# Block-inverse merge levels repacked: two chunks per 128x128 transpose and product, with new bank halves, event counts and a zeroed operand

A Trainium2 kernel in raw Bass, reviewed for correctness before it was run.

## The reference

~~~python
import jax, jax.numpy as jnp
from jax import lax
import numpy as np
D_MODEL = 1024
BATCH = 1
SEQ = 1024
DEPTH = 2
N_MIXERS = 2
EPS = 1e-6
A_HEADS = 8
A_HEAD_DIM = D_MODEL // A_HEADS
A_KEY_DIM = A_HEADS * A_HEAD_DIM
A_VAL_DIM = A_HEADS * A_HEAD_DIM
A_QKV_DIM = 2 * A_KEY_DIM + A_VAL_DIM
A_IN_DIM = A_QKV_DIM + A_VAL_DIM + 2 * A_HEADS
CONV_WIDTH = 4
CHUNK = 64
B_HEADS = 8
B_HEAD_DIM = D_MODEL // B_HEADS
B_WIDTH = B_HEADS * B_HEAD_DIM
B_IN_DIM = 4 * B_WIDTH
Q_BLOCK = 128
N_A_LAYERS = (DEPTH + 1) // 2
N_B_LAYERS = DEPTH // 2
kernel_name = 'hybrid_gated_deltanet_stick_breaking'
def rmsnorm(x, w):
    xf = x.astype(jnp.float32)
    y = xf * lax.rsqrt(jnp.mean(xf * xf, axis=-1, keepdims=True) + EPS) * w.astype(jnp.float32)
    return y.astype(x.dtype)
def l2norm(x):
    xf = x.astype(jnp.float32)
    return xf * lax.rsqrt(jnp.sum(xf * xf, axis=-1, keepdims=True) + EPS)
def causal_depthwise_conv(x, w):
    K, C = w.shape
    return lax.conv_general_dilated(
        x, w[:, None, :].astype(x.dtype), window_strides=(1,), padding=[(K - 1, 0)],
        dimension_numbers=('NWC', 'WIO', 'NWC'), feature_group_count=C)
def chunk_gated_delta_rule(q, k, v, g, beta):
    Bsz, T, H, Dk = q.shape
    Dv = v.shape[-1]
    N = T // CHUNK
    def to_chunks(a):
        a = a.reshape((Bsz, N, CHUNK, H) + a.shape[3:])
        return jnp.moveaxis(a, 3, 2)
    q, k, v, g, beta = map(to_chunks, (q, k, v, g, beta))
    g = jnp.cumsum(g, axis=-1)
    idx = jnp.arange(CHUNK)
    causal = idx[:, None] >= idx[None, :]
    strict = idx[:, None] > idx[None, :]
    decay = jnp.exp(jnp.where(causal, g[..., :, None] - g[..., None, :], -jnp.inf))
    kb = k * beta[..., None]
    vb = v * beta[..., None]
    lower = jnp.where(strict, jnp.einsum('bnhik,bnhjk->bnhij', kb, k) * decay, 0.0)
    tri = lower + jnp.eye(CHUNK, dtype=jnp.float32)
    rhs = jnp.concatenate([vb, kb * jnp.exp(g)[..., None]], axis=-1)
    sol = lax.linalg.triangular_solve(tri, rhs, left_side=True, lower=True)
    u = sol[..., :Dv]
    w = sol[..., Dv:]
    attn_intra = jnp.einsum('bnhik,bnhjk->bnhij', q, k) * decay
    q_g = q * jnp.exp(g)[..., None]
    k_tail = k * jnp.exp(g[..., -1:] - g)[..., None]
    g_last = jnp.exp(g[..., -1])
    xs = tuple(jnp.moveaxis(a, 1, 0) for a in (u, w, attn_intra, q_g, k_tail, g_last))
    def step(S, inp):
        u_i, w_i, a_i, qg_i, kt_i, gl_i = inp
        v_new = u_i - jnp.einsum('bhck,bhkv->bhcv', w_i, S)
        o_i = jnp.einsum('bhck,bhkv->bhcv', qg_i, S) + jnp.einsum('bhij,bhjv->bhiv', a_i, v_new)
        S = S * gl_i[..., None, None] + jnp.einsum('bhck,bhcv->bhkv', kt_i, v_new)
        return S, o_i
    S0 = jnp.zeros((Bsz, H, Dk, Dv), jnp.float32)
    _, o = lax.scan(step, S0, xs)
    return o.transpose(1, 0, 3, 2, 4).reshape(Bsz, T, H, Dv)
def gated_deltanet_branch(h, w_in, conv_w, a_log, dt_bias, o_norm, w_out):
    Bsz, T, _ = h.shape
    proj = h @ w_in
    qkv, z, b_logit, a_logit = jnp.split(
        proj, [A_QKV_DIM, A_QKV_DIM + A_VAL_DIM, A_QKV_DIM + A_VAL_DIM + A_HEADS], axis=-1)
    qkv = jax.nn.silu(causal_depthwise_conv(qkv, conv_w))
    q, k, v = jnp.split(qkv, [A_KEY_DIM, 2 * A_KEY_DIM], axis=-1)
    q = l2norm(q.reshape(Bsz, T, A_HEADS, A_HEAD_DIM)) * (A_HEAD_DIM ** -0.5)
    k = l2norm(k.reshape(Bsz, T, A_HEADS, A_HEAD_DIM))
    v = v.reshape(Bsz, T, A_HEADS, A_HEAD_DIM).astype(jnp.float32)
    beta = jax.nn.sigmoid(b_logit.astype(jnp.float32))
    g = -jnp.exp(a_log.astype(jnp.float32)) * jax.nn.softplus(
        a_logit.astype(jnp.float32) + dt_bias.astype(jnp.float32))
    o = chunk_gated_delta_rule(q, k, v, g, beta)
    o = rmsnorm(o, o_norm) * jax.nn.silu(z.reshape(Bsz, T, A_HEADS, A_HEAD_DIM).astype(jnp.float32))
    return o.reshape(Bsz, T, A_VAL_DIM).astype(h.dtype) @ w_out
def stick_breaking_branch(h, w_in, w_out):
    Bsz, T, _ = h.shape
    proj = h @ w_in
    q, k, v, gate = jnp.split(proj, 4, axis=-1)
    def heads(t):
        return t.reshape(Bsz, T, B_HEADS, B_HEAD_DIM).transpose(0, 2, 1, 3)
    q, k, v = heads(q), heads(k), heads(v)
    nb = T // Q_BLOCK
    q_blocks = q.reshape(Bsz, B_HEADS, nb, Q_BLOCK, B_HEAD_DIM).transpose(2, 0, 1, 3, 4)
    key_pos = jnp.arange(T)
    scale = B_HEAD_DIM ** -0.5
    def block(args):
        q_blk, start = args
        qpos = start + jnp.arange(Q_BLOCK)
        mask = key_pos[None, :] < qpos[:, None]
        z = jnp.einsum('bhqd,bhsd->bhqs', q_blk, k).astype(jnp.float32) * scale
        log_1m = jnp.where(mask, jax.nn.log_sigmoid(-z), 0.0)
        tail = lax.cumsum(log_1m, axis=3, reverse=True) - log_1m
        A = jnp.where(mask, jnp.exp(jax.nn.log_sigmoid(z) + tail), 0.0)
        return jnp.einsum('bhqs,bhsd->bhqd', A.astype(v.dtype), v)
    o = lax.map(block, (q_blocks, jnp.arange(nb) * Q_BLOCK))
    o = o.transpose(1, 0, 3, 2, 4).reshape(Bsz, T, B_WIDTH)
    return (o * jax.nn.silu(gate)) @ w_out
def setup_inputs(seed: int = 0) -> dict:
    key = jax.random.key(seed)
    ks = jax.random.split(key, 14)
    f32 = jnp.float32
    x = jax.random.normal(ks[0], (BATCH, SEQ, D_MODEL), f32)
    norm_w = 1.0 + 0.02 * jax.random.normal(ks[1], (DEPTH, D_MODEL), f32)
    a_w_in = jax.random.normal(ks[2], (N_A_LAYERS, D_MODEL, A_IN_DIM), f32) * D_MODEL ** -0.5
    a_conv_w = jax.random.normal(ks[3], (N_A_LAYERS, CONV_WIDTH, A_QKV_DIM), f32) * CONV_WIDTH ** -0.5
    a_a_log = jnp.log(jax.random.uniform(ks[4], (N_A_LAYERS, A_HEADS), f32, 1.0, 16.0))
    dt = jnp.exp(jax.random.uniform(ks[5], (N_A_LAYERS, A_HEADS), f32, np.log(1e-3), np.log(1e-1)))
    a_dt_bias = dt + jnp.log(-jnp.expm1(-dt))
    a_o_norm = 1.0 + 0.02 * jax.random.normal(ks[6], (N_A_LAYERS, A_HEAD_DIM), f32)
    a_w_out = jax.random.normal(ks[7], (N_A_LAYERS, A_VAL_DIM, D_MODEL), f32) * A_VAL_DIM ** -0.5
    b_w_in = jax.random.normal(ks[8], (N_B_LAYERS, D_MODEL, B_IN_DIM), f32) * D_MODEL ** -0.5
    b_w_out = jax.random.normal(ks[9], (N_B_LAYERS, B_WIDTH, D_MODEL), f32) * B_WIDTH ** -0.5
    final_norm_w = 1.0 + 0.02 * jax.random.normal(ks[10], (D_MODEL,), f32)
    return {'x': x, 'norm_w': norm_w, 'a_w_in': a_w_in, 'a_conv_w': a_conv_w, 'a_a_log': a_a_log,
            'a_dt_bias': a_dt_bias, 'a_o_norm': a_o_norm, 'a_w_out': a_w_out,
            'b_w_in': b_w_in, 'b_w_out': b_w_out, 'final_norm_w': final_norm_w}
def reference(x, norm_w, a_w_in, a_conv_w, a_a_log, a_dt_bias, a_o_norm, a_w_out, b_w_in, b_w_out, final_norm_w):
    h = x
    for i in range(DEPTH):
        u = rmsnorm(h, norm_w[i])
        j = i // N_MIXERS
        if i % N_MIXERS == 0:
            h = h + gated_deltanet_branch(u, a_w_in[j], a_conv_w[j], a_a_log[j], a_dt_bias[j],
                                          a_o_norm[j], a_w_out[j])
        else:
            h = h + stick_breaking_branch(u, b_w_in[j], b_w_out[j])
    return rmsnorm(h, final_norm_w)
_drawn_inputs = setup_inputs
def setup_inputs(seed=0):
    import zlib
    import numpy as np
    out = dict(_drawn_inputs(seed))
    spreads = {}
    factors = {}
    for name, (base, spread) in spreads.items():
        noise = np.random.default_rng([zlib.crc32(name.encode()), seed]).standard_normal(out[name].shape)
        drawn = base * np.exp(spread * noise) if base else spread * noise
        out[name] = __import__('jax').numpy.asarray(drawn.astype(out[name].dtype))
    for name, factor in factors.items():
        out[name] = (out[name] * factor).astype(out[name].dtype)
    return out
~~~

## The kernel before

This version passed the check below.

Parts that the change does not touch are left out, as marked.

~~~python
from contextlib import ExitStack
from math import log
import concourse.bass as bass
from concourse import mybir
ALU = mybir.AluOpType
ACT = mybir.ActivationFunctionType
F32 = mybir.dt.float32
F32R = mybir.dt.float32r
P = 128
D = 1024
T = 1024
KB = D // P
NC = T // P
H = 8
HALF = 512
MMS = 3 * KB
EPS = 1e-6
SMALL = 16
BLOCKS = P // SMALL
FIRST_LEVEL = 4
LEVELS = 4
SIDE = P // 2
BIG = 1e30
LN_EXP = "natural_log_exp_and_others"
SLOTS = 3 * NC
ROWS_AT = 7
LEVEL_AT = (None, 14, 17, 20)
TAPS_AT = {0: (8, 9), 1: (10, 11), 13: (0,), 14: (1, 2), 16: (3,), 17: (4, 5), 19: (6, 7)}
SLOT_FILL = (6, 9, 10, 8, 2, 8, 10, 11, 11, 11, 11, 11, 10, 8, 6, 6, 8, 6, 6, 8, 6, 6, 6, 8)
FILL_FIRST = (8, 8, 8, 7, 3, 7, 8, 9, 9, 9, 9, 8, 6, 5) + (4,) * 10
FILL_6 = (6, 9, 10, 8, 2, 8, 10, 9, 9, 9, 8, 8) + (6,) * 7 + (8, 6, 6, 6, 3)
FILL_7 = (10,) + (9,) * 23
HI_AT, LO_AT = (16, 4), (17, 13)
LO_AT_LAST = 5
EARLY = 6
HOME = 5
LATE_AT = {(6, 18): (6, 0), (7, 5): (6, 1), (7, 17): (7, 0)}
STEP_FILL = ((12, 23), (10, 15), (9, 13), (8, 11), (0, 15), (0, 12), (0, 2), (15, 23))
FIRST_FILL = 6
ORDER = ("p1", "p6", "p2", "p7", "p5", "p4", "p3")
SECOND_BANK = ("p6", "p7", "p4")
STARTS = ("p1", "p6", "p5")
BY_ACT, BY_DVE = ("p1", "p2"), ("p6", "p7", "p5", "p4", "p3")
PAIRS = 2 * H
RING = 4
# ... lines 46 to 50 left out
def build(nc, x, norm_w, a_w_in, a_conv_w, a_a_log, a_dt_bias, a_o_norm, a_w_out,
          b_w_in, b_w_out, final_norm_w, out):
    V, A, G, PE = nc.vector, nc.scalar, nc.gpsimd, nc.tensor
    resid = nc.dram_tensor("resid", (2, KB, P, T), F32).ap()
    o_rows = nc.dram_tensor("o_rows", (EARLY, P, 2, T), F32).ap()
    b_rows = nc.dram_tensor("b_rows", (H - 1, P, 2, T), F32).ap()
# ... lines 57 to 62 left out
    with ExitStack() as ctx:
        def sb(name, shape, dt=F32, stack=ctx):
            return stack.enter_context(nc.sbuf_tensor(name, shape, dt))
        def sem(name):
            return ctx.enter_context(nc.semaphore(name))
        psum = ctx.enter_context(nc.psum_tensor("psum", [P, 8, HALF], F32))
# ... lines 69 to 90 left out
        NORM_COL, ONORM_COL = 96, 120
# ... lines 92 to 233 left out
        rs_ready = sig("rs_ready", 2)
        norm_done = sig("norm_done", 2)
        args_ready = sig("args_ready", 3)
        dec_ready = sig("dec_ready", 3)
        dec_mask = sig("dec_mask", 1)
        gram_ready = sig("gram_ready", 4)
        gram_done = sig("gram_done", 4)
        qg_done = sig("qg_done", 1)
        tok_ready = sig("tok_ready", 4)
        tok_done = sig("tok_done", 4)
        lb_done = [sig(f"lb_done{g}", LEVELS) for g in range(2)]
        small_in, row_done = sig("small_in", 3), sig("row_done", SMALL - 1)
        terms_done, small_done = sig("terms_done", SMALL - 1), sig("small_done", SMALL - 1)
        t0_done = [sig(f"t0_done{g}", 1) for g in range(2)]
        INV_MM = 3 * LEVELS - 3
        INV_EV = 3 * LEVELS - 4
        inv_mm = [sig(f"inv_mm{g}", INV_MM) for g in range(2)]
        inv_ev = [sig(f"inv_ev{g}", INV_EV) for g in range(2)]
        inv_up = [sig(f"inv_up{g}", LEVELS - 1) for g in range(2)]
        small_const = sem("small_const")
        ks_ready = sig("ks_ready", NC - 1)
        rhs_done = sig("rhs_done", NC - 1)
        vn_ready = sig("vn_ready", NC)
        vn_done = sig("vn_done", NC)
        su_ready = sig("su_ready", NC - 1)
        state_done = sig("state_done", NC - 1)
        o_ready = sig("o_ready", 2)
        osq_done = sig("osq_done", 2)
        o_copied = sig("o_copied", 2)
        osum_ready = sig("osum_ready", 2)
        oln_done = sig("oln_done", 2)
        ors_ready = sig("ors_ready", 2)
        on_done = sig("on_done", 2)
        og_done = sig("og_done", 2)
        bqk_done = sig("bqk_done", 4)
        gn_done = sig("gn_done", 1)
# ... lines 270 to 291 left out
        B_COLS = (0, D, 3 * D, 2 * D)
        SEQ = ["gate"] + [(part, h) for h in range(2) for part in "qkv"]
# ... lines 294 to 296 left out
        TAIL = [("out", cb) for cb in range(KB)] + [("again", cb) for cb in range(2, KB)]
        SEQ += TAIL
        NUMBER = {key: n for n, key in enumerate(SEQ)}
        FIRST, FREED = {}, {}
# ... lines 301 to 307 left out
        LAST_GROUP = FIRST["last", 0]
# ... lines 309 to 345 left out
        def split_hi(key):
# ... lines 347 to 352 left out
            elif n >= 2:
                A.wait_ge(proj_ready, FREED[SEQ[n - 2]])
            A.activation(hi_tiles(key), raw_tiles(key), ACT.Copy).then_inc(hi_done, 1)
        def split_lo(key):
            G.wait_ge(hi_done, NUMBER[key] + 1)
# ... lines 358 to 361 left out
        BY_K = ("gate", ("early", 0), ("out", 0))
        def products(key, first, last):
            n, by_k, ks = NUMBER[key], key in BY_K, heads_of(key)
            for m in range(first, last):
# ... lines 366 to 403 left out
        GROUP = 3 * KB // 2
        PAIR = 7 * GROUP
        FACTORS = 4 + 7 * (PAIRS - 1)
# ... lines 407 to 432 left out
        def factor_hi(f):
# ... lines 434 to 436 left out
            else:
# ... lines 438 to 441 left out
                A.wait_ge(pair_ready, 3 if f < 6 else 4 if f < 8 else f - RING + 1)
            A.activation(ring(w_hi, f), left(f), ACT.Copy).then_inc(s_hi, 1)
        def factor_sums(p):
            raw = raw_of(p)
# ... lines 446 to 458 left out
        LO_DVE = [(name, j) for name in ("p1", "p2", "b12", "p3", "p6") for j in range(KB // 2)]
        LO_POOL = [(name, j) for name in ("p5", "p7", "p4") for j in range(KB // 2)]
        HALF_KB = KB // 2
        T_ORDER = [("p5", j) for j in range(HALF_KB)] + [(name, j) for j in range(HALF_KB) for name in ("p7", "p6", "p4")]
        HI_ORDER = [(name, j) for name in ("p1", "p2") for j in range(HALF_KB)] + \
            [("b12", 0)] + [(name, j + (name == "b12")) for j in range(HALF_KB - 1) for name in ("b12", "p5")] + \
            [("p5", HALF_KB - 1)] + [("p3", j) for j in range(HALF_KB)] + \
            [(name, j) for j in range(HALF_KB) for name in ("p6", "p7")] + [("p4", j) for j in range(HALF_KB)]
        def plain_products(first, last):
            for m in range(first, last):
                g, k, part = m // MMS, m % MMS // 3, m % 3
# ... lines 470 to 481 left out
                if k == KB - 1 and part == 2:
                    mm.then_inc(pair_ready, 1)
        def pair_products(p, first, last):
            for m in range(first, last):
                g, j, part = m // GROUP, m % GROUP // 3, m % 3
# ... lines 487 to 521 left out
        SECOND_BANKS = (3, 5)
        OUT_AT = ((0, 1), (1, 3), (3, 5), (5, 6), (6, 7), (7, 7), (7, 7), (7, 7))
        SECOND_AT = {3: ((0, 2), (0, 0)), 4: ((2, 4), (0, 0)), 5: ((4, 6), (0, 1)), 6: ((6, 7), (1, 2)), 7: ((7, 7), (2, 4))}
        FIRST_HALVES = ((("out", 0), 1), (("out", 1), 1), (("out", 0), 0), (("out", 1), 0))
        def second_block(half, first, last):
            if first == 0 and last > 0:
                PE.wait_ge(lo_done, NUMBER["out", 1] + 1)
# ... lines 529 to 535 left out
        QUARTERS = [slice(HALF + i * 2 * P, HALF + (i + 1) * 2 * P) for i in range(2)]
        FIN_BEHIND = {TAIL[9 + n]: n for n in range(4)}
        def in_all(fill):
            return [sum(fill[:s + 1]) for s in range(len(fill))]
        FILLS = {-1: ([(part, 1) for part in "qkv"], 0, in_all(FILL_FIRST))}
        for t in range(H - 2):
            FILLS[t] = ([("z", t)] + [(part, t + 2) for part in "qkv"], 0, in_all(SLOT_FILL))
        ENDING = [("z", H - 2), ("z", H - 1)] + [("early", cb) for cb in range(KB)]
# ... lines 544 to 549 left out
        PACKED_AFTER = 4
        def fill(t, s, skip=0, stop=None):
# ... lines 552 to 555 left out
            for key in blocks:
                size = 6 * heads_of(key)
                lo, hi = max(first, 0), min(last, size)
                if lo < hi:
                    products(key, lo, hi)
                first, last = first - size, last - size
        def ended(t, s):
            blocks, first, last = fill_range(t, s)
            ends = []
            for key in blocks:
                size = 6 * heads_of(key)
                for half, end in enumerate((size - 3 if key in BY_K else size // 2, size)):
                    if first < end <= last:
                        ends.append((key, half))
                first, last = first - size, last - size
            return ends
        def blocks_ended(t, s):
            return [key for key, half in ended(t, s) if half == 1]
        def corners(n):
            return psum[0:SIDE, n, 0:4 * SIDE].rearrange("p (i c) -> p i c", i=4)
        def columns(view, l, side):
            return view.rearrange("p n (b t s) -> p n b t s", t=2, s=SMALL << (l - 1))[:, :, :, side]
        def packed(view, l):
            return view.rearrange("p n (b s) -> p n b s", s=SMALL << (l - 1))
        def changed_rows(l):
            return P - (SMALL << (l - 1))
        def half_range(half):
            return slice(half * HALF, (half + 1) * HALF)
        STEP_AT = [sum(sum(STEP_FILL, ())[:n]) for n in range(2 * NC + 1)]
        class Fill:
            def __init__(self, run, unit):
                self.run, self.unit, self.done = run, unit, 0
            def to(self, products_before):
                while self.run is not None and self.done + self.unit <= products_before:
                    self.run(self.done // self.unit)
                    self.done += self.unit
        Q_BLOCKS = list(range(NC - 1, -1, -1))
        GROUPS = [(s, g) for s in range(NC) for g in range((Q_BLOCKS[s] + 4) // 4)]
        def group_size(s, g):
            return min(4, Q_BLOCKS[s] + 1 - 4 * g)
        def half_of(tensor, half):
            return tensor[:, 4 * half:4 * half + 4, :]
        def bank(n, blocks=4):
# ... lines 599 to 601 left out
        ACT_HOME = (2, 5)
# ... lines 603 to 606 left out
        FIN_BANKS = (2, 4, 6, 2, 4, 6, 0, 2)
        gate_bank = banks(2).rearrange("p (n c) -> p n c", n=NC)
        CONSTS_A = 11 + 3 * LEVELS
        GATE_RAW = 5
        @block.sync
        def _(sp):
# ... lines 613 to 615 left out
            sp.dma_start(rows[NORM_COL:NORM_COL + 2 * KB, :], norm_w.rearrange("l (b c) -> (l b) c", c=P)
                         ).then_inc(par_in, 16)
            sp.dma_start(rows[ONORM_COL:ONORM_COL + 1, :], a_o_norm).then_inc(par_in, 16)
            for cb in range(KB):
                c = slice(cb * P, (cb + 1) * P)
# ... lines 621 to 736 left out
        def _(pool):
            def select(view, base, channel, pattern, op, fill, n):
                pool.wait_ge(consts, n)
                G.affine_select(out=view, in_=view, compare_op=op, fill=fill, base=base,
                                pattern=pattern, channel_multiplier=channel).then_inc(consts, 1)
            G.memset(ident[:, :], 0.0).then_inc(consts, 1)
            select(ident[:, :], 0, 1, [[-1, P]], ALU.not_equal, 1.0, 1)
            def add_squares(rnd, cb):
                sq_done.wait(pool, rnd, cb + 1)
                if cb >= 2:
                    acc_done.wait(pool, rnd, cb - 1)
                G.tensor_tensor(acc[:, :], acc[:, :], sq[:, cb % 2], ALU.add).then_inc(acc_done.handle, 1)
            n = 2
# ... lines 750 to 755 left out
            def blocks_of(view, size, odd, n):
# ... lines 757 to 759 left out
                select(view, (2 * size if odd else size) - 1, -1,
                       [[(2 if odd else 1) * size, pairs]] + [[0, m] for m in view.shape[2:]], ALU.is_ge, 0.0, n + 1)
            def levels(first, last, n):
                for l in range(first, last):
                    size = 1 << (l + FIRST_LEVEL - 1)
# ... lines 765 to 785 left out
            assert n == CONSTS_A
            pool.wait_ge(consts, CONSTS_A)
            pool.wait_ge(consts_d, 2)
            G.tensor_copy(after[:, :], after_f).then_inc(masks_done, 1)
            G.tensor_copy(ones_r[:, :], ones[:, :]).then_inc(masks_done, 1)
            def decay_sums(h, n):
                if n == 0 and h > 0:
                    for g in range(2):
                        inv_mm[g].wait(pool, h - 1, INV_MM)
                G.tensor_tensor(sumT[:, n], upto[:, :].unsqueeze(1).broadcast_to((P, NC, P)),
                                g_parts[:, n].bitcast(F32)[:, h, :].unsqueeze(2).broadcast_to((P, NC, P)),
                                ALU.mult).then_inc(sum_in.handle, 1)
            def level_mask(h, l, g):
                if l == 0:
                    gram_done.wait(pool, h, 2 * g + 1)
                elif l == 1:
                    small_in.wait(pool, h, 1)
                else:
                    inv_mm[g].wait(pool, h, 3 * (l - 1) - 1)
                if l == 0:
                    G.tensor_tensor(Lb[:, g], half_of(dec, g), level[:, l:l + 1].broadcast_to((P, 4, P)), ALU.mult
                                    ).then_inc(lb_done[g].handle, 1)
                else:
                    mask = columns(level[:, l:l + 1], l, 0)
                    G.tensor_tensor(packed(Lb[:, g, :, 0:SIDE], l), columns(half_of(dec, g), l, 0),
                                    mask.broadcast_to((P, 4, *mask.shape[2:])), ALU.mult
                                    ).then_inc(lb_done[g].handle, 1)
            def prepare(h, s):
                if s == 3:
                    args_ready.wait(pool, h, 3)
                    dT = decT[:, h % 2]
                    G.tensor_tensor(dT, dT, upto[:, :].unsqueeze(1).broadcast_to((P, NC, P)), ALU.mult
                                    ).then_inc(dec_mask.handle, 1)
                for l, at in enumerate((5, 6, LEVEL_AT[1] + 1, LEVEL_AT[2] + 1)):
                    if s == at:
                        for g in range(2):
                            level_mask(h, l, g)
                if s >= SLOTS - 2 and h + 1 < H:
                    decay_sums(h + 1, s - (SLOTS - 2))
            split_lo(("k", 0))
            split_lo(("v", 0))
            pool.wait_ge(gate_dve, GATE_RAW + 1)
            for n in range(2):
                decay_sums(0, n)
            split_lo(("q", 1))
            split_lo(("k", 1))
            for t in range(-1, H):
                for s in range(SLOTS):
                    if t + 1 < H:
                        prepare(t + 1, s)
                    if (t, s) == (H - 2, 13):
                        t0_done[1].wait(pool, H - 1, 1)
                        split_lo(("early", 1))
                    for key in blocks_ended(t, s):
                        if after_next(key)[0] != "out" and key != ("z", H - 1):
                            split_lo(after_next(key))
            def add_b_squares():
                for cb in range(1, KB):
                    pool.wait_ge(b_sq, cb + 1)
                    if cb > 1:
                        pool.wait_ge(b_acc, cb - 1)
                    r = half_range(0)
                    G.tensor_tensor(acc[:, r], acc[:, r], sq[:, cb % 2, r], ALU.add).then_inc(b_acc, 1)
            def input_lo(name, first=0, last=HALF_KB):
                for j in range(first, last):
                    pool.wait_ge(ub_hi, HI_ORDER.index((name, j)) + 1)
                    src = b12[:, j] if name == "p4" else right(o_raw, t_raw, name, j)
                    G.tensor_tensor(right(u_lo, t_lo, name, j), src, right(u_hi, t_hi, name, j).bitcast(F32),
# ... lines 854 to 871 left out
            def scale_gate(h):
                p = 2 * h + 1
                if h == 0:
                    pool.wait_ge(nrs_done, 2)
                pool.wait_ge(pair_act, 2 * p + 4)
                pool.wait_ge(pair_dve, 5 * p)
                G.tensor_tensor(b_raw[:, 2], b_raw[:, 2], rsb[:, :], ALU.mult).then_inc(gn_done.handle, 1)
            factor_sums(2)
# ... lines 880 to 893 left out
        def _(act):
# ... lines 895 to 899 left out
            def input_hi(name, j):
# ... lines 901 to 910 left out
                else:
                    act.wait_ge(t_made, T_ORDER.index((name, j)) + 1)
                    if name == "p4":
                        src = b12[:, j]
                        act.wait_ge(pair_ready, 4)
                A.activation(dst, src, ACT.Copy, scale=scale).then_inc(ub_hi, 1)
            def scaled_b12(j):
                A.activation(b12[:, j], xT(j)[:, half_range(1)], ACT.Copy,
# ... lines 919 to 939 left out
            def output_upper(h, part_no):
                t = half_range(1 - part_no)
                bo_done.wait(act, h, part_no + 1)
                A.activation(o_part[:, 1, t], o_row[:, 0, t], ACT.Copy).then_inc(bo_hi, 1)
            def take(key, half, dst):
                act.wait_ge(proj_ready, FIRST[key] + half + 1)
                A.activation(dst, psum[:, half], ACT.Copy).then_inc(proj_taken, 1)
            A.preload_act_table_set(LN_EXP)
            act.wait_ge(cols_done, 1)
            for cb in range(KB):
                u_upper(cb)
                square(0, cb)
                if cb in ACT_HOME:
                    A.activation(xT(cb), turned(cb), ACT.Copy).then_inc(xt_act, 1)
                if cb == 0:
                    split_hi("gate")
# ... lines 956 to 974 left out
            act.wait_ge(gate_dve, GATE_RAW)
            A.activation(g_parts[:, 0], graw[:, :, :], ACT.Copy).then_inc(graw_hi, 1)
            act.wait_ge(gate_pe, 4)
            gsum = [psum[:, 4, 64 * i:64 * i + 64].rearrange("p (h n) -> p h n", h=H) for i in range(3)]
# ... lines 979 to 982 left out
            def square_kq(h, n):
                if h > 0:
                    for g in range(2):
                        if n == 0:
                            lb_done[g].wait(act, h - 1, LEVELS)
                        else:
                            inv_mm[g].wait(act, h - 1, INV_MM)
                silu_kq.wait(act, h, turn_of(h, n) + 1)
                A.activation(sq_kq[n], conv[:, 1 - n], ACT.Square).then_inc(sq_ready.handle, 1)
                sq_ready.wait(act, h, turn_of(h, n) + 1)
                A.activation(sq_hi[:, n], sq_kq[n], ACT.Copy).then_inc(sq_hi_done.handle, 1)
                if turn_of(h, n) == 1:
                    A.preload_act_table_set(LN_EXP)
# ... lines 996 to 1025 left out
            def stored_hi(t, half):
# ... lines 1027 to 1029 left out
                elif t > 0:
                    act.wait_ge(o_out[1], 16 * t)
                A.activation(o_part_a[:, 0], o_gated[:, :], ACT.Copy).then_inc(oa_hi, 1)
            def recur(t, s):
                n = s // 3
                if s % 3 == 1:
                    vn_ready.wait(act, t, n + 1)
                    A.activation(v_new[:, :], psum[:, 2, P:2 * P], ACT.Copy).then_inc(vn_done.handle, 1)
                if s == 12:
                    square_o(t, 0)
# ... lines 1040 to 1043 left out
            def prepare(h, s):
# ... lines 1045 to 1052 left out
                        ln_done.wait(act, h, n + 1)
                        A.activation(rs_kq[n], rs_kq[n], ACT.Exp, scale=-0.5,
                                     bias=(0.0, q_scale[:, 0:1])[n]).then_inc(rs_ready.handle, 1)
                if s == 2:
                    for n, (dst, bk) in enumerate(((flat(decT[:, c]), 6), (eg, 4))):
                        args_ready.wait(act, h, n + 1)
                        A.activation(dst, banks(bk), ACT.Exp).then_inc(dec_ready.handle, 1)
                if s == 3:
                    norm_done.wait(act, h, 1)
                    args_ready.wait(act, h, 3)
                    A.activation(flat(dec), banks(4), ACT.Copy).then_inc(dec_ready.handle, 1)
                if s == LEVEL_AT[1] - 1:
                    qg_done.wait(act, h, 1)
                for l in range(1, LEVELS):
                    if s == LEVEL_AT[l] - 1:
                        if l < LEVELS - 1:
                            for g in range(2):
                                if l == 1:
                                    t0_done[g].wait(act, h, 1)
                                else:
                                    inv_up[g].wait(act, h, l - 1)
                                A.activation(packed(inv_first[:, g], l), columns(half_of(invT[:, h % 2], g), l, 0),
                                             ACT.Copy).then_inc(inv_ev[g].handle, 1)
                        for g in range(2):
                            inv_mm[g].wait(act, h, 3 * l - 2)
                            if l < LEVELS - 1:
                                A.activation(inv[0:SIDE, g], psum[0:SIDE, 4 + 2 * g].rearrange("p (i c) -> p i c", i=4),
                                             ACT.Copy).then_inc(inv_ev[g].handle, 1)
                            else:
                                A.activation(inv[0:SIDE, g, :, 0:SIDE], corners(4 + 2 * g), ACT.Copy
                                             ).then_inc(inv_ev[g].handle, 1)
                    if s == LEVEL_AT[l]:
                        for g in range(2):
                            inv_mm[g].wait(act, h, 3 * l - 1)
                            A.activation(Xs[0:SIDE, g, :, 0:SIDE], corners(4 + 2 * g), ACT.Copy
                                         ).then_inc(inv_ev[g].handle, 1)
            split_hi(("v", 0))
            split_hi(("q", 1))
            for n in (1, 0):
                silu_conv(0, 1 - n)
                square_kq(0, n)
            split_hi(("k", 1))
            for t in range(-1, H):
                for s in range(SLOTS):
                    if s == 0 and t >= 1:
                        norm_scale(t - 1, 1)
                    if t >= 0:
                        recur(t, s)
                    if t + 1 < H:
                        prepare(t + 1, s)
                    if s == 7:
# ... lines 1104 to 1142 left out
            def take_plain(g):
                act.wait_ge(pair_ready, g + 1)
                A.activation(b_raw[:, g % 2, half_range(g // 2)], psum[:, g % 2], ACT.Copy).then_inc(pair_act, 1)
            def take_pair(p, name):
                first = 0 if p % 2 == 0 else 2
                n, dst = (1, b_raw[:, first + 1]) if name == "p1" else (2, b_raw[:, first])
                act.wait_ge(pair_ready, place(p, name) + 1)
                if p >= 2:
# ... lines 1151 to 1154 left out
                    else:
                        bg_done.wait(act, p // 2 - 1, 1)
                A.activation(dst[:, half_range(0)], pair_bank(p, name), ACT.Copy).then_inc(pair_act, 1)
            def ended_pair(f):
                p, name = (f - 4) // 7 + 1, ORDER[(f - 4) % 7]
# ... lines 1160 to 1201 left out
            def last_upper(part_no):
                t = half_range(1 - part_no)
                bo_done.wait(act, H - 1, part_no + 1)
                A.activation(u_hi[:, H - 1, t], o_raw[:, H - 1, t], ACT.Copy).then_inc(u_hi_done, 1)
            def attend(h, follow):
                fill = Fill(None if not follow else lambda e: ended_pair(14 * h + 11 + e), GROUP)
# ... lines 1208 to 1265 left out
        def _(dve):
# ... lines 1267 to 1331 left out
            def rms_by_tokens(rnd):
                dve.wait_ge(rst_ready, rnd + 1)
                V.tensor_copy(rs_tok[:, :], psum[:, 5, 0:NC]).then_inc(rst_done, 1)
            V.memset(rows[:, :], 0.0).then_inc(consts_d, 1)
            V.memset(ones[:, :], 1.0).then_inc(consts_d, 1)
            V.memset(q_scale[:, :], -0.5 * log(P)).then_inc(consts_d, 1)
# ... lines 1338 to 1481 left out
            def gram(h, half):
# ... lines 1483 to 1485 left out
                for i in range(4):
                    n = 4 * half + i
                    L = V.scalar_tensor_tensor(out=dec[:, n, :], in0=psum[:, (6, 4)[half], i * P:(i + 1) * P],
# ... lines 1489 to 1502 left out
            def small_blocks(h):
# ... lines 1504 to 1506 left out
                V.tensor_reduce(small_L[:, :, :], flat4(Lb).rearrange("p (n b c) -> p n c b", n=NC, b=BLOCKS),
                                axis=mybir.AxisListType.X, op=ALU.add).then_inc(small_in.handle, 1)
                V.tensor_copy(small_T[:, :, :], own).then_inc(small_in.handle, 1)
                small_in.wait(dve, h, 1)
                V.tensor_tensor(small_L[:, :, :], own, small_L[:, :, :], ALU.subtract).then_inc(small_in.handle, 1)
            def broadcast_row(h, r):
                small_in.wait(dve, h, 3)
                V.stream_shuffle(row_L[:, r % 2, :, 0:r + 1], small_L[:, :, 0:r + 1],
                                 [SMALL * (i // SMALL) + r for i in range(32)]).then_inc(row_done.handle, 1)
            def solve_row(h, r):
                row_done.wait(dve, h, r)
# ... lines 1518 to 1526 left out
            def prepare(h, s):
# ... lines 1528 to 1535 left out
                if s == 5:
                    dec_ready.wait(dve, h, 2)
                    V.tensor_tensor(flat(qT[:, c]), flat(qT[:, c]), eg, ALU.mult).then_inc(qg_done.handle, 1)
                if s == 6:
                    small_blocks(h)
# ... lines 1541 to 1544 left out
                if s == 12:
                    small_done.wait(dve, h, SMALL - 1)
                    for g in range(2):
                        V.tensor_tensor(half_of(invT[:, c], g).rearrange("p n (b r) -> p n b r", b=BLOCKS),
                                        small_T[:, 4 * g:4 * g + 4, :].unsqueeze(2).broadcast_to((P, 4, BLOCKS, SMALL)),
                                        own_block[:, :].unsqueeze(1).unsqueeze(3).broadcast_to((P, 4, BLOCKS, SMALL)),
                                        ALU.mult).then_inc(t0_done[g].handle, 1)
                    tokens(h, 0)
                for l in range(1, LEVELS):
                    if s == LEVEL_AT[l] + 1:
                        for g in range(2):
# ... lines 1556 to 1559 left out
                            V.tensor_tensor(joined, joined, packed(change, l), ALU.subtract
                                            ).then_inc(inv_up[g].handle, 1)
                if s == 22:
                    tokens(h, 1)
# ... lines 1564 to 1643 left out
            def mask(h, s):
                qb = Q_BLOCKS[s]
                diag = banks(2 + 2 * (s % 2))[:, qb * P:(qb + 1) * P]
                sc_ready.wait(dve, h, s + 1)
                V.tensor_tensor(diag, diag, causal[:, :], ALU.min).then_inc(mask_done.handle, 1)
            def softplus_sum(h, s):
                w, slot, bk = (Q_BLOCKS[s] + 1) * P, s % 2, 2 + 2 * (s % 2)
# ... lines 1651 to 1805 left out
        def _(pe):
# ... lines 1807 to 1829 left out
            pe.wait_ge(par_in, 48)
            PE.transpose(psum[:, 0, 0:P], rows[:, :], ident[:, :]).then_inc(cols_ready, 1)
            pe.wait_ge(cols_done, 1)
            for cb in range(KB):
# ... lines 1834 to 1873 left out
            def recur(t, s):
# ... lines 1875 to 1880 left out
                if s % 3 == 1:
                    if n == 0:
                        for g in range(2):
                            inv_up[g].wait(pe, t, LEVELS - 1)
                        tok_done.wait(pe, t, 4)
                        if t > 0:
# ... lines 1887 to 1889 left out
                    PE.matmul(psum[:, 2, P:2 * P], invT[:, c, n, :], rhs[:, :] if n > 0 else v_beta[:, 0, :],
                              start=True, stop=True).then_inc(vn_ready.handle, 1)
                    if n == 4:
                        osq_done.wait(pe, t, 1)
                        o_copied.wait(pe, t, 1)
                    if n > 0:
                        PE.matmul(psum[:, 3, quarter], state[:, n % 2], qT[:, c, n, :], start=True, stop=False)
                if s % 3 == 2:
                    vn_done.wait(pe, t, n + 1)
                    if n < NC - 1:
                        PE.matmul(psum[:, 2, 2 * P:3 * P], k_tail[:, n, :], v_new[:, :], start=True, stop=True
                                  ).then_inc(su_ready.handle, 1)
                    if n == 0 and t > 0:
                        osq_done.wait(pe, t - 1, 2)
                        o_copied.wait(pe, t - 1, 2)
                    mm = PE.matmul(psum[:, 3, quarter], v_new[:, :], decT[:, c, n, :], start=n == 0, stop=True)
                    if n % 4 == 3:
                        mm.then_inc(o_ready.handle, 1)
            def turn(h, s):
                l, c = LEVEL_AT.index(s + 1), h % 2
                for g in range(2):
                    if l < LEVELS - 1:
                        inv_ev[g].wait(pe, h, 3 * l - 2)
                    else:
                        inv_up[g].wait(pe, h, l - 1)
                    for i in range(4):
                        if l < LEVELS - 1:
                            mm = PE.transpose(psum[0:SIDE, 4 + 2 * g, i * P:(i + 1) * P], inv_first[:, g, i], ident[:, :])
                        else:
                            mm = PE.transpose(corners(4 + 2 * g)[:, i], invT[0:SIDE, c, 4 * g + i, 0:SIDE],
                                              ident[0:SIDE, 0:SIDE])
                    mm.then_inc(inv_mm[g].handle, 1)
            def prepare(h, s, t):
                c = h % 2
                if s == 0:
                    if h > 0:
                        tok_done.wait(pe, h - 1, 4)
                        for g in range(2):
                            inv_up[g].wait(pe, h - 1, LEVELS - 1)
                    for n in range(2):
                        if n == 1 and t >= 1:
                            sum_squares_o(t - 1, 1)
                        sq_lo_done.wait(pe, h, n + 1 if h > 0 else 2)
                        for half in range(2):
                            for i, part in enumerate((sq_hi[:, n], sq_lo[n][:, :])):
                                mm = PE.matmul(psum[:, 4 + 2 * n + half], ones_r[:, :], part[:, half_range(half)],
# ... lines 1936 to 1962 left out
                if s in (12, 22):
                    half = 0 if s == 12 else 1
                    gram_done.wait(pe, h, 4)
                    silu_v.wait(pe, h, 1)
                    for n, src in enumerate((flat(kT[:, c]), conv[:, 2])):
                        for i in range(4):
                            blk = 4 * half + i
                            mm = PE.transpose(psum[:, ((5, 7), (4, 6))[half][n], i * P:(i + 1) * P],
                                              src[:, blk * P:(blk + 1) * P], ident[:, :])
                        mm.then_inc(tok_ready.handle, 1)
                if s == LEVEL_AT[LEVELS - 1] - 1:
                    turn(h, s)
                for l in range(1, LEVELS):
                    if s == LEVEL_AT[l]:
                        for g in range(2):
                            lb_done[g].wait(pe, h, l + 1)
                            inv_ev[g].wait(pe, h, min(3 * l - 1, INV_EV - 1))
                            for i in range(4):
                                second = columns(invT[:, c, 4 * g + i:4 * g + i + 1], l, 1)[:, 0]
                                mm = PE.matmul(corners(4 + 2 * g)[:, i], Lb[:, g, i, 0:SIDE], second,
                                               start=True, stop=True)
                            mm.then_inc(inv_mm[g].handle, 1)
                    if s == LEVEL_AT[l] + 1:
                        if l == 1:
                            tok_done.wait(pe, h, 2)
                            if h > 0:
                                oln_done.wait(pe, h - 1, 1)
                        for g in range(2):
                            inv_ev[g].wait(pe, h, min(3 * l, INV_EV))
                            for i in range(4):
                                rows = changed_rows(l)
                                mm = PE.matmul(psum[0:rows, 5 + 2 * g, i * SIDE:(i + 1) * SIDE], inv[0:SIDE, g, i, 0:rows],
                                               Xs[0:SIDE, g, i, 0:SIDE], start=True, stop=True)
                            mm.then_inc(inv_mm[g].handle, 1)
            for t in range(-1, H):
                for s in range(SLOTS):
                    if s == 0 and t == H - 1:
                        sum_squares_o(t - 1, 1)
                    done = 0
                    if (t, s) == (-1, 0):
                        done = FILL_FIRST[0]
                        fill(t, s)
                    if t >= 0:
                        recur(t, s)
                    if t + 1 < H:
                        prepare(t + 1, s, t)
                    if t + 1 < H and s + 1 in LEVEL_AT[1:LEVELS - 1]:
                        done = PACKED_AFTER
                        fill(t, s, 0, done)
# ... lines 2012 to 2018 left out
            for i in range(2 * KB):
                last_group(i)
            def late_squares(first, last):
                for cb in range(first, last):
                    pe.wait_ge(b_sq, KB + cb + 1)
                    PE.matmul(psum[:, 3], ones[:, :], late_square(cb), start=cb == 0, stop=cb == KB - 1).then_inc(b_sum, 1)
                if last == KB:
                    PE.matmul(psum[:, 2], ones[:, :], acc[:, half_range(0)], start=True, stop=True).then_inc(nsum_ready, 1)
            plain_products(0, 2 * MMS)
            late_squares(0, HALF_KB)
# ... lines 2029 to 2031 left out
            pair_products(1, 0, 2 * GROUP)
            def project(h, first, last):
                for p in range(2):
                    lo, hi = max(first - PAIR * p, 0), min(last - PAIR * p, PAIR)
# ... lines 2036 to 2151 left out
_INS = ["x", "norm_w", "a_w_in", "a_conv_w", "a_a_log", "a_dt_bias", "a_o_norm", "a_w_out",
        "b_w_in", "b_w_out", "final_norm_w"]
def kernel(**inputs):
# ... lines 2155 to 2159 left out
    for name in _INS:
        a = np.ascontiguousarray(inputs[name])
        arrays[f"in_{name}"] = a
        args.append(nc.dram_tensor(f"in_{name}", a.shape, mybir.dt.from_np(a.dtype), kind="ExternalInput").ap())
    out = nc.dram_tensor("out", inputs["x"].shape, F32, kind="ExternalOutput").ap()
# ... lines 2165 to 2168 left out
~~~

## The change

The three merge levels that build the inverse of each chunk's unit lower-triangular matrix ran four half-size transposes and products per group. The new version packs two chunks into one full 128x128 operand, so each group needs two transposes, two first products and two second products per level. The cross-chunk blocks are removed by copying only the diagonal corners into a buffer that GpSimd zeroes once per head. The transposed operand and the first product get separate halves of the same PSUM bank, so the first product no longer has to follow the evacuation of the transpose.

~~~diff
--- before.py
+++ after.py
@@ -245,13 +245,14 @@
         small_in, row_done = sig("small_in", 3), sig("row_done", SMALL - 1)
         terms_done, small_done = sig("terms_done", SMALL - 1), sig("small_done", SMALL - 1)
         t0_done = [sig(f"t0_done{g}", 1) for g in range(2)]
         INV_MM = 3 * LEVELS - 3
-        INV_EV = 3 * LEVELS - 4
+        INV_EV = 4 * LEVELS - 4
         inv_mm = [sig(f"inv_mm{g}", INV_MM) for g in range(2)]
         inv_ev = [sig(f"inv_ev{g}", INV_EV) for g in range(2)]
         inv_up = [sig(f"inv_up{g}", LEVELS - 1) for g in range(2)]
         small_const = sem("small_const")
+        cross_zero = sig("cross_zero", 1)
         ks_ready = sig("ks_ready", NC - 1)
         rhs_done = sig("rhs_done", NC - 1)
         vn_ready = sig("vn_ready", NC)
         vn_done = sig("vn_done", NC)
@@ -570,10 +571,27 @@
                 first, last = first - size, last - size
             return ends
         def blocks_ended(t, s):
             return [key for key, half in ended(t, s) if half == 1]
-        def corners(n):
-            return psum[0:SIDE, n, 0:4 * SIDE].rearrange("p (i c) -> p i c", i=4)
+        PAIRS_OF = 2
+        def packed_ev(l):
+            return 4 * l - 3
+        def turned_ev(l):
+            return 4 * l - 2
+        def product_ev(l):
+            return turned_ev(l) + 2
+        def pair_columns(m):
+            return slice(m * P, (m + 1) * P)
+        def masked(g):
+            return Lb[:, g, 0:PAIRS_OF, :].rearrange("p m (i c) -> p (m i) c", c=SIDE)
+        def turned_pairs(g):
+            return inv[:, g, 0:PAIRS_OF, :]
+        def crossed(g):
+            return inv[:, g, PAIRS_OF:2 * PAIRS_OF, :]
+        def turn_bank(g):
+            return psum[:, 4 + 2 * g, 0:PAIRS_OF * P].rearrange("p (m c) -> p m c", c=P)
+        def product_bank(g):
+            return psum[:, 4 + 2 * g, PAIRS_OF * P:2 * PAIRS_OF * P].rearrange("p (m c) -> p m c", c=P)
         def columns(view, l, side):
             return view.rearrange("p n (b t s) -> p n b t s", t=2, s=SMALL << (l - 1))[:, :, :, side]
         def packed(view, l):
             return view.rearrange("p n (b s) -> p n b s", s=SMALL << (l - 1))
@@ -806,9 +824,9 @@
                     G.tensor_tensor(Lb[:, g], half_of(dec, g), level[:, l:l + 1].broadcast_to((P, 4, P)), ALU.mult
                                     ).then_inc(lb_done[g].handle, 1)
                 else:
                     mask = columns(level[:, l:l + 1], l, 0)
-                    G.tensor_tensor(packed(Lb[:, g, :, 0:SIDE], l), columns(half_of(dec, g), l, 0),
+                    G.tensor_tensor(packed(masked(g), l), columns(half_of(dec, g), l, 0),
                                     mask.broadcast_to((P, 4, *mask.shape[2:])), ALU.mult
                                     ).then_inc(lb_done[g].handle, 1)
             def prepare(h, s):
                 if s == 3:
@@ -819,8 +837,11 @@
                 for l, at in enumerate((5, 6, LEVEL_AT[1] + 1, LEVEL_AT[2] + 1)):
                     if s == at:
                         for g in range(2):
                             level_mask(h, l, g)
+                if s == 7:
+                    qg_done.wait(pool, h, 1)
+                    G.memset(inv[:, :, PAIRS_OF:2 * PAIRS_OF, :], 0.0).then_inc(cross_zero.handle, 1)
                 if s >= SLOTS - 2 and h + 1 < H:
                     decay_sums(h + 1, s - (SLOTS - 2))
             split_lo(("k", 0))
             split_lo(("v", 0))
@@ -1064,29 +1085,27 @@
                 if s == LEVEL_AT[1] - 1:
                     qg_done.wait(act, h, 1)
                 for l in range(1, LEVELS):
                     if s == LEVEL_AT[l] - 1:
-                        if l < LEVELS - 1:
-                            for g in range(2):
-                                if l == 1:
-                                    t0_done[g].wait(act, h, 1)
-                                else:
-                                    inv_up[g].wait(act, h, l - 1)
-                                A.activation(packed(inv_first[:, g], l), columns(half_of(invT[:, h % 2], g), l, 0),
-                                             ACT.Copy).then_inc(inv_ev[g].handle, 1)
+                        for g in range(2):
+                            if l == 1:
+                                t0_done[g].wait(act, h, 1)
+                            else:
+                                inv_up[g].wait(act, h, l - 1)
+                            A.activation(packed(inv_first[:, g], l), columns(half_of(invT[:, h % 2], g), l, 0),
+                                         ACT.Copy).then_inc(inv_ev[g].handle, 1)
                         for g in range(2):
                             inv_mm[g].wait(act, h, 3 * l - 2)
-                            if l < LEVELS - 1:
-                                A.activation(inv[0:SIDE, g], psum[0:SIDE, 4 + 2 * g].rearrange("p (i c) -> p i c", i=4),
-                                             ACT.Copy).then_inc(inv_ev[g].handle, 1)
-                            else:
-                                A.activation(inv[0:SIDE, g, :, 0:SIDE], corners(4 + 2 * g), ACT.Copy
-                                             ).then_inc(inv_ev[g].handle, 1)
+                            A.activation(turned_pairs(g), turn_bank(g), ACT.Copy).then_inc(inv_ev[g].handle, 1)
                     if s == LEVEL_AT[l]:
                         for g in range(2):
                             inv_mm[g].wait(act, h, 3 * l - 1)
-                            A.activation(Xs[0:SIDE, g, :, 0:SIDE], corners(4 + 2 * g), ACT.Copy
-                                         ).then_inc(inv_ev[g].handle, 1)
+                            if l == 1 and g == 0:
+                                cross_zero.wait(act, h, 1)
+                            for i in range(2):
+                                own = slice(i * SIDE, (i + 1) * SIDE)
+                                A.activation(crossed(g)[own, :, own], product_bank(g)[own, :, own], ACT.Copy
+                                             ).then_inc(inv_ev[g].handle, 1)
             split_hi(("v", 0))
             split_hi(("q", 1))
             for n in (1, 0):
                 silu_conv(0, 1 - n)
@@ -1907,18 +1926,12 @@
                         mm.then_inc(o_ready.handle, 1)
             def turn(h, s):
                 l, c = LEVEL_AT.index(s + 1), h % 2
                 for g in range(2):
-                    if l < LEVELS - 1:
-                        inv_ev[g].wait(pe, h, 3 * l - 2)
-                    else:
-                        inv_up[g].wait(pe, h, l - 1)
-                    for i in range(4):
-                        if l < LEVELS - 1:
-                            mm = PE.transpose(psum[0:SIDE, 4 + 2 * g, i * P:(i + 1) * P], inv_first[:, g, i], ident[:, :])
-                        else:
-                            mm = PE.transpose(corners(4 + 2 * g)[:, i], invT[0:SIDE, c, 4 * g + i, 0:SIDE],
-                                              ident[0:SIDE, 0:SIDE])
+                    inv_ev[g].wait(pe, h, packed_ev(l))
+                    for m in range(PAIRS_OF):
+                        first = inv_first[:, g, 2 * m:2 * m + 2, :].rearrange("p i c -> p (i c)")
+                        mm = PE.transpose(turn_bank(g)[:, m], first, ident[:, :])
                     mm.then_inc(inv_mm[g].handle, 1)
             def prepare(h, s, t):
                 c = h % 2
                 if s == 0:
@@ -1975,25 +1988,23 @@
                 for l in range(1, LEVELS):
                     if s == LEVEL_AT[l]:
                         for g in range(2):
                             lb_done[g].wait(pe, h, l + 1)
-                            inv_ev[g].wait(pe, h, min(3 * l - 1, INV_EV - 1))
-                            for i in range(4):
-                                second = columns(invT[:, c, 4 * g + i:4 * g + i + 1], l, 1)[:, 0]
-                                mm = PE.matmul(corners(4 + 2 * g)[:, i], Lb[:, g, i, 0:SIDE], second,
-                                               start=True, stop=True)
+                            for m in range(PAIRS_OF):
+                                pair = invT[:, c, 4 * g + 2 * m:4 * g + 2 * m + 2]
+                                second = pair.rearrange("p n (b t s) -> p (n b) t s", t=2, s=SMALL << (l - 1))[:, :, 1]
+                                mm = PE.matmul(product_bank(g)[:, m], Lb[:, g, m, :], second, start=True, stop=True)
                             mm.then_inc(inv_mm[g].handle, 1)
                     if s == LEVEL_AT[l] + 1:
                         if l == 1:
                             tok_done.wait(pe, h, 2)
                             if h > 0:
                                 oln_done.wait(pe, h - 1, 1)
                         for g in range(2):
-                            inv_ev[g].wait(pe, h, min(3 * l, INV_EV))
-                            for i in range(4):
-                                rows = changed_rows(l)
-                                mm = PE.matmul(psum[0:rows, 5 + 2 * g, i * SIDE:(i + 1) * SIDE], inv[0:SIDE, g, i, 0:rows],
-                                               Xs[0:SIDE, g, i, 0:SIDE], start=True, stop=True)
+                            inv_ev[g].wait(pe, h, product_ev(l))
+                            for m in range(PAIRS_OF):
+                                mm = PE.matmul(psum[:, 5 + 2 * g, pair_columns(m)], turned_pairs(g)[:, m], crossed(g)[:, m],
+                                               start=True, stop=True)
                             mm.then_inc(inv_mm[g].handle, 1)
             for t in range(-1, H):
                 for s in range(SLOTS):
                     if s == 0 and t == H - 1:
~~~

## The check

The check is the build for the chip, then a run in the instruction-level simulator with its race detector on. The run must end, and the outputs must be finite and agree with the reference within bounds. The ways it can end:

A. it passes
B. a data race: two accesses to the same memory (SBUF, PSUM or DRAM) that nothing orders, a PSUM bank conflict among them
C. a semaphore race: a wait that different increments can meet, or an increment or clear that is not ordered with a wait and can change what the wait sees
D. deadlock or hang: instructions wait on each other for ever, whether the build finds the cycle, the simulator stops, or the run times out
E. NaN or inf turns up in an output or on the way
F. wrong values: finite, but they differ from the reference by more than the check allows
G. a read of memory that was never written or still holds another tile's data, or an access out of bounds
H. the build refuses the kernel: no space, an operand or instruction that the hardware rules do not allow, or a check of the builder such as low-precision accumulation
I. the chip stops the program with an error

## The review, before the run

**Event counts.** Per group and level, ACT now increments `inv_ev` once for the packed copy, once for the turned copy and twice for the crossed copies. That is 4 × 3 = 12, which equals `INV_EV = 4 * LEVELS - 4`. `packed_ev` gives 1, 5, 9 and `product_ev` gives 4, 8, 12, matching ACT's order. `inv_mm` stays at turn, product, final per level, so the old `3 * l - 2`, `3 * l - 1` and Pool waits still fit.

**Algebra.** The turn yields `turned[(i c), p] = inv_first[p, i, c]`. The first product holds the wanted blocks at i = i' and cross-chunk junk elsewhere. Only `[own, :, own]` is copied, and the rest of `crossed` is zero. The second product therefore gives `inv_first_i @ X_i` at columns `i * SIDE`, where DVE already reads. Writing all 128 rows instead of `changed_rows(l)` is harmless. At l = 3, rows 64 to 127 of the first columns of `invT` are zero.

**Shapes.** `inv_first[:, g, 2m:2m+2]` flattens contiguously. `(n b)` merges because 128 is the block count times 2s. `masked(g)` fills all of `Lb[:, g, 0:2, :]`. No operand is read unwritten. `inv` needs 128 partitions; its declaration is not shown, but the old `0:SIDE` slicing suggests it has them.

**The memset.** `G.memset(inv[:, :, PAIRS_OF:...])` follows `qg_done.wait(pool, h, 1)`. Pool has also waited on `args_ready` 3 and on the previous head's `inv_mm` 9, so earlier readers of this storage are done. ACT waits on `cross_zero` before its first crossed copy of each head: one increment and one wait value per head, eight heads. DVE issues the `qg_done` multiply at s = 5, before `small_blocks`, so Pool's wait at s = 7 closes no cycle.

**SBUF reuse.** The `Lb` mask for l = 2 and 3 waits on `inv_mm` 2 and 5, after PE's product read it. `turned_pairs` and `crossed` are rewritten only after `inv_up(l-1)`, which follows the previous second product.

**PSUM banks 4 and 6: least trust.** `turn_bank(g)` is columns 0:256 of bank 4 + 2g, and `product_bank(g)` is columns 256:512 of the same 2 KiB bank. ACT reads the first half in `A.activation(turned_pairs(g), turn_bank(g), ACT.Copy)`. PE writes the second half in `PE.matmul(product_bank(g)[:, m], ...)`.

The old product loop had `inv_ev[g].wait(pe, h, min(3 * l - 1, INV_EV - 1))`, which put the write behind that read. The new loop keeps only `lb_done[g].wait(pe, h, l + 1)`. `turned_ev` survives only inside `product_ev`, which is waited on one step later.

Other orderings do not cover it:
- `lb_done` for l = 1 comes from Pool at s = 6, long before the turn. For l = 2 and 3 it depends on the previous level's product.
- `packed_ev(l)` precedes the turned copy.
- The `vn_done` wait in PE's `recur(t, 14)` is met by ACT's `recur(t, 13)`, which ACT runs before the turned copies of `prepare(t + 1, 13)`.
- For t = -1 there is no `recur`, and `FILL_FIRST[13] - PACKED_AFTER` leaves one fill product between turn and product.

No visible wait orders ACT's read of bank 4 or 6 before PE's write of it. The bytes are disjoint, so values stay right if nothing checks banks. The Trainium skill's PSUM page says a TensorE write and a ScalarE read of one bank and quadrant collide even at disjoint columns. All four quadrants are involved here. The remaining doubt is whether the detector works by bank or by byte, or needs actual overlap in time.

The next level's turn waits on `packed_ev`, after all the previous level's bank reads. Tokens at s = 22 follow `product_ev(3)` = 12. Both are safe.

Chances: A 0.30, B 0.60, C 0.01, D 0.02, E 0.01, F 0.02, G 0.01, H 0.02, I 0.01.

Forecast: B

## The result

The version failed with a data race.

~~~text
PsumBankConflict: PSUM bank conflict (core 0): Activation READ(psum) and the earlier PE WRITE(psum) both use PSUM bank 4, partitions 0-31, and nothing orders them: the earlier instruction is PE instruction #439 and engine Activation is only synchronized with PE instructions through #434. Two engines may not access one 2048-byte PSUM bank within the same 32-partition quadrant at the same time, reads included and whether or not their bytes overlap (here partitions 0-127 on PE and 0-127 on Activation): the bank is one single-ported RAM per partition and the hardware does not arbitrate. On trn2 the NEFF runs to completion and NRT reports TRAINIUM_NC_ERROR_TYPE_PSUM_COLLISION (NRT_EXEC_COMPLETED_WITH_ERR, code 1004), a colliding read can return corrupted data and a colliding Activation or DVE write is mostly dropped; measured for every pairing of a PE write, an Activation read or write and a DVE read or write in one block, clean across quadrants and across banks. Order the two with a semaphore wait, or put them on different banks. (neuron-cc's scheduler fences such pairs, in a pass concourse does not run; Tile serializes the accesses to each PSUM bank.)
Prior Instruction I-7675 :  PE Matmult out=[dt.float32@psum_set+2432:[[4096, 128], [1, 128]]] in=[dt.float32@invT_set+272:[[2048, 128], [32, 8], [1, 16]], dt.float32@Lb_set+128:[[1024, 128], [1, 128]]] start_tensor_calc=True stop_tensor_calc=True tile_size=(128, 128) tile_position=(0, 0)  update:S[inv_mm0]++1
Current Instruction I-1273 : ACT Activation wait:S[inv_mm0]>=1 out=[dt.float32@inv_set:[[1024, 128], [1, 256]]] in=[dt.float32@psum_set+2048:[[4096, 128], [1, 256]], 0, 1, 0] func=ActivationFunctionType.Copy  update:S[inv_ev0]++1
~~~

## The repair

A later version passed the same check. Against the failing version:

~~~diff
--- before.py
+++ after.py
@@ -1983,18 +1983,19 @@
                             mm = PE.transpose(psum[:, ((5, 7), (4, 6))[half][n], i * P:(i + 1) * P],
                                               src[:, blk * P:(blk + 1) * P], ident[:, :])
                         mm.then_inc(tok_ready.handle, 1)
                 if s == LEVEL_AT[LEVELS - 1] - 1:
                     turn(h, s)
                 for l in range(1, LEVELS):
                     if s == LEVEL_AT[l]:
                         for g in range(2):
                             lb_done[g].wait(pe, h, l + 1)
+                            inv_ev[g].wait(pe, h, turned_ev(l))
                             for m in range(PAIRS_OF):
                                 pair = invT[:, c, 4 * g + 2 * m:4 * g + 2 * m + 2]
                                 second = pair.rearrange("p n (b t s) -> p (n b) t s", t=2, s=SMALL << (l - 1))[:, :, 1]
                                 mm = PE.matmul(product_bank(g)[:, m], Lb[:, g, m, :], second, start=True, stop=True)
                             mm.then_inc(inv_mm[g].handle, 1)
                     if s == LEVEL_AT[l] + 1:
                         if l == 1:
                             tok_done.wait(pe, h, 2)
                             if h > 0:
~~~

## Why

**The cause.** Each group's turn and first product share one PSUM bank, as before; the change moves them to separate halves of it. `turn_bank(g)` is columns 0:256 of bank `4 + 2 * g`, and `product_bank(g)` is columns 256:512 of the same bank. PE writes the transposes into the first half, and ACT copies them out with `A.activation(turned_pairs(g), turn_bank(g), ACT.Copy)`. PE then writes the first product into the second half.

Before the change, the product loop held `inv_ev[g].wait(pe, h, min(3 * l - 1, INV_EV - 1))`. With the old counts that gives 2, 5 and 7, which is the increment of ACT's evacuation copy at each level. The change deletes this wait. Only `lb_done[g].wait(pe, h, l + 1)` stays in front of the product, and it counts Pool's masks, not ACT's copy. `turned_ev` is used only inside `product_ev`, which guards the second product one step later.

**The message, decoded.** A bank holds 512 fp32 values, so bank 4 starts at element 2048.
- The ACT read is at `psum_set+2048` with 256 columns, which is `turn_bank(0)`. Its wait is `inv_mm0 >= 1`, and `3 * l - 2` is 1 at level 1.
- The PE write is at `psum_set+2432`, which is column 384 of bank 4: `product_bank(0)[:, 1]`. `Lb_set+128` is group 0, m = 1. `invT_set+272` is 2 × 128 + 16, so it is chunk 2, the second side of 16-wide blocks, in buffer c = 0. This is level 1 of an even head, and the wait value 1 points to head 0.

The wait on this ACT copy is `inv_mm0 >= 1`, which the group 0 transposes satisfy. The distance from #434 to #439 fits the code if #434 is the last group 0 transpose. Two group 1 transposes follow, then one fill product (`FILL_FIRST[13]` is 5, and `PACKED_AFTER` takes 4), then the two group 0 products. Some of the lines that place this fill are left out, so the count is consistent rather than proven.

The bytes are disjoint. The detector works by bank and 32-partition quadrant, and both instructions cover partitions 0-127, so disjoint columns do not help.

**The repair.** It adds one line, `inv_ev[g].wait(pe, h, turned_ev(l))`, before the product. Per level ACT increments `inv_ev` for the packed copy (4l - 3), the turned copy (4l - 2) and two crossed copies (4l - 1, 4l). The wait therefore asks for 2, 6 and 10, each met only once the turned copy has finished. PE cannot write the first product into the bank while ACT reads the transposes out of it.

This is a cure and not a silencing, because it puts back the order the old wait gave. It cannot deadlock with that copy, because the copy waits only for transposes that PE issued earlier. Nothing else changed between the failing and the passing version. The pair packing, the GpSimd memset with `cross_zero`, the new `INV_EV` and the corner copies are therefore not at fault.

**Not settled.** The run stopped at its first conflict. By reading, group 1 in bank 6 and levels 2 and 3 lack the same order: no line shown between those turns and products waits for the turned copy. The message reports missing order and does not show that the two accesses would overlap in time. Putting the product in a different free bank would also separate them (not run), but no free bank is shown.

## On a chip

Yes, whenever the two accesses overlap in time: the tool message and the Trainium skill's PSUM page say that a TensorE write and a ScalarE read in one bank and quadrant collide even on disjoint columns, that the run ends with status 1004, and that the ACT copy can take wrong data into `inv`. Whether they would overlap at this spot was not measured.

## The review in hindsight

The forecast was right, and so was the place. The deciding step was to compare the deleted wait with what remained: "The new loop keeps only `lb_done[g].wait(pe, h, l + 1)`", and to notice that `turned_ev` survives only inside `product_ev`. The review then tried other candidate orderings (`lb_done`, `packed_ev`, `vn_done`), ruled each out by what meets it and where that stands in the code, and counted the fill left between turn and product at t = -1. Its count of one fill product agrees with the distance between #434 and #439.

One reservation was larger than it needed to be. "The remaining doubt is whether the detector works by bank or by byte, or needs actual overlap in time" kept 0.30 on a pass. The check runs with a race detector and lists a PSUM bank conflict under B, and the PSUM page the review cited makes the bank and quadrant the unit of conflict. Those two together supported a firmer forecast.

The guess that `inv` has 128 partitions is confirmed by the message's `inv_set:[[1024, 128], [1, 256]]`.

## What to carry to other kernels

When two uses of a PSUM tile move to separate columns, check whether they are still in one 2 KiB bank. On trn2 the unit of conflict is bank by 32-partition quadrant, so disjoint bytes do not remove the need for a wait between PE's write and another engine's read. For each wait a change deletes, name every pair of accesses it used to order and find the line that now orders each pair. A helper that gives a semaphore count, such as `turned_ev`, but is never waited on directly is a reason to look for a lost wait.
